# A change to a kernel

A Trainium2 kernel in raw Bass. Each change is traced through the code before it is run; then its result is given, and at the end why.

## The inputs

From the reference program:

~~~python
D_MODEL = 1024
BATCH = 1
SEQ = 512
DEPTH = 2
POOL_GROUPS = 4
POOL_WINDOWS = (2, 4, 8, 16)
POOL_WIDTH = 3 * D_MODEL // 8
POOL_GROUP_DIM = POOL_WIDTH // POOL_GROUPS
CONV_WIDTH = 3 * D_MODEL // 8
HEAD_DIM = 64
DIL_CONFIGS = ((128, 1), (512, 4), (2048, 16))
HEADS_PER_GROUP = 4
ATTN_HEADS = HEADS_PER_GROUP * len(DIL_CONFIGS)
ATTN_WIDTH = ATTN_HEADS * HEAD_DIM
ATTN_OUT_WIDTH = HEADS_PER_GROUP * HEAD_DIM
ROT_DIM = HEAD_DIM // 4
ROPE_THETA = 500000.0
QUERY_BLOCK = 128
N_BRANCHES = 3
IN_SPLITS = (POOL_WIDTH, CONV_WIDTH, CONV_WIDTH, CONV_WIDTH, ATTN_WIDTH, ATTN_WIDTH, ATTN_WIDTH, N_BRANCHES * D_MODEL)
IN_WIDTH = POOL_WIDTH + 3 * CONV_WIDTH + 3 * ATTN_WIDTH + N_BRANCHES * D_MODEL
MEM_LEN = 256
MEM_HEADS = 4
MEM_HEAD_DIM = D_MODEL // 8
MEM_WIDTH = MEM_HEADS * MEM_HEAD_DIM
D_FF = ((8 * D_MODEL // 3 + 127) // 128) * 128
CONV_K = 3
RMS_EPS = 1e-6
GRID_W = 64
CTX_LEN = 256
ROPE_THETA_2 = 10000.0
ROPE_FREQS = HEAD_DIM // 4
A_HEADS = 8
def setup_inputs(seed=0):
    out = dict(first_inputs(seed))
    for name, value in second_inputs(seed + 1).items():
        if name != "x":
            out[name + "_2"] = value
    return out
def setup_inputs(seed=0):
    import zlib
    import numpy as np
    out = dict(_drawn_inputs(seed))
    spreads = {}
    factors = {'b_mod_2': 2.853,
     'norm_g_2': 4.641,
     'qk_norm_a_2': 8.0,
     'diff_lambda_2': 5.485,
     'diff_subln_2': 8.0,
     'sink_c_2': 8.0,
     'rpb_d_2': 8.0}
    for name, (base, spread) in spreads.items():
        noise = np.random.default_rng([zlib.crc32(name.encode()), seed]).standard_normal(out[name].shape)
        drawn = base * np.exp(spread * noise) if base else spread * noise
        out[name] = __import__('jax').numpy.asarray(drawn.astype(out[name].dtype))
    for name, factor in factors.items():
        out[name] = (out[name] * factor).astype(out[name].dtype)
    return out
~~~

## The kernel

This version passes the check below. Parts that the changes do not touch are left out, as marked.

~~~python
from contextlib import ExitStack, contextmanager
import concourse.bass as bass
from concourse import mybir
ALU = mybir.AluOpType
ACT = mybir.ActivationFunctionType
AX = mybir.AxisListType
F32 = mybir.dt.float32
F32R = mybir.dt.float32r
I32 = mybir.dt.int32
P = 128
DEPTH = 2
D = 1024
KB = D // P
T = 512
TC = 256
TA = T + TC
# ... lines 17 to 39 left out
MOD_CHUNK = 6
MOD_LAYER = MOD_CHUNK * KB
# ... lines 42 to 59 left out
    def at(self, name, more=0):
        return self.n[name] + more + self.var[name]
    def add(self, name, k=1):
        self.n[name] += k
# ... lines 64 to 75 left out
def build(nc, stream, modw, crow, x, mem, params1, positions, consts, poolw, masks, ctx, params2, small2, rope2, band, rpb, out):
    with ExitStack() as stack:
# ... lines 78 to 80 left out
        def place(name, shape, dt=F32, at=None):
# ... lines 82 to 93 left out
        ONES = place("ONES", [P, P])
# ... lines 95 to 110 left out
        SQ = place("SQ", [P, 2, TA], at=S0)
        ACC = place("ACC", [P, TA], at=S0 + 2 * TA)
        RS = place("RS", [P, TA], at=S0 + 3 * TA)
        TMP = place("TMP", [P, 2, TA], at=S0 + 4 * TA)
        Z = top[0]
# ... lines 116 to 118 left out
        Y = place("Y", [P, KB, T], at=Z)
# ... lines 120 to 167 left out
        def place2(name, shape, dt=F32):
# ... lines 169 to 207 left out
        Y2 = place("Y2", [P, KB, TA], at=at_u2 + 2 * KB * TA)
# ... lines 209 to 212 left out
        PS = stack.enter_context(nc.psum_tensor("PS", [P, 8, T], F32))
        FLAT = PS[:].rearrange("p b n -> p (b n)")
# ... lines 215 to 249 left out
        def turned_of(k):
            par = k % 2
            if plain(k):
# ... lines 253 to 257 left out
                c0 = T if all_keys(k) else 0
# ... lines 259 to 324 left out
        def bank(b, n=T):
            return PS[:, b, 0:n]
# ... lines 327 to 329 left out
        taken = [sem("taken0"), sem("taken1")]
# ... lines 331 to 333 left out
        x_ready, sq_ready, sq_taken = sem("x_ready"), sem("sq_ready"), sem("sq_taken")
# ... lines 335 to 345 left out
        crow_in, crow_ready, mod_used = sem("crow_in"), sem("crow_ready"), sem("mod_used")
        lam_ready, y_squared = sem("lam_ready"), sem("y_squared")
# ... lines 348 to 374 left out
        def _(sp):
            sp.dma_start(ONES[:], consts[:, P:2 * P]).then_inc(ones_in, 16)
# ... lines 377 to 404 left out
        def _(pool):
            for l in range(DEPTH):
                before_up = (l + 1) * UNITS_1 - DOWN_UNITS * KB - 2 * FF
                if l:
                    pool.wait_ge(mod_used, l * MOD_LAYER)
                pool.wait_ge(units_done, before_up - 2 * HEADS - KB)
                for v in range(2):
                    pool.dma_start(CROW[v][:], crow[v * D:(v + 1) * D].partition_broadcast(P)).then_inc(crow_in, 16)
                pool.wait_ge(units_done, before_up + 1)
                for u in range(MOD_LAYER):
                    if u >= 2:
                        pool.wait_ge(mod_used, l * MOD_LAYER + u - 1)
                    pool.dma_start(MODW[u % 2][:], modw[l * MOD_LAYER + u, :, :]).then_inc(modw_in[u % 2], 16)
            def keep_low(dst, src, hi, n):
                pool.wait_ge(kept_high, n)
                nc.gpsimd.tensor_tensor(dst, src, hi.bitcast(F32), ALU.subtract).then_inc(kept_low, 1)
# ... lines 421 to 451 left out
            def zero_outputs(l):
                pool.wait_ge(x_ready, KB * (DEPTH * 3 + 2 * l + 1))
                nc.gpsimd.memset(Y2[:], 0.0).then_inc(y_zero, 1)
# ... lines 455 to 484 left out
        def _(pe):
# ... lines 486 to 496 left out
            def set_in(p):
                pe.wait_ge(taken[p], m.at(f"use{p}", 1))
                m.add(f"use{p}")
            def sets_idle():
                for p in range(2):
                    pe.wait_ge(taken[p], m.at(f"use{p}", 1))
            def chunk(hi, lo, n=T, ready=False):
                slot = unit_in()
                set_in(slot)
                for k in range(KB):
# ... lines 507 to 509 left out
                    last = products(bank(3 * slot, n), slot, k, hi[:, k, 0:n], lo[:, k, 0:n], k == 0, k == KB - 1)
                unit_out(last)
            def chunk_pair(hi, lo):
                slots = [(m.n["units"] + x) % SLOTS for x in range(2)]
                keep_clock(16)
# ... lines 515 to 517 left out
                for k in range(KB + LAG):
                    if k < KB:
                        m.add("lo")
                        pe.wait_ge(lo_ready, m.at("lo"))
                        last = products(bank(3 * slots[0]), slots[0], k, hi[:, k, :], lo[:, k, :], k == 0, k == KB - 1)
                        if k == KB - 1:
                            unit_out(last)
                    if k >= LAG:
                        last = products(bank(3 * slots[1]), slots[1], k - LAG, hi[:, k - LAG, :], lo[:, k - LAG, :], k == LAG, k == KB + LAG - 1)
                unit_out(last)
# ... lines 528 to 540 stand in the diff
                for k in range(KB):
                    m.add("sq")
                    pe.wait_ge(sq_ready, m.at("sq"))
                    for c0 in range(0, n, T):
                        c1 = min(c0 + T, n)
                        last = nc.tensor.matmul(FLAT[:, 6 * T + c0:6 * T + c1], ONES[:], SQ[:, k % 2, c0:c1], start=k == 0, stop=k == KB - 1,
                                                skip_group_check=True)
# ... lines 548 to 573 left out
            def memory_sums():
                for k in range(KB):
                    m.add("sq")
                    pe.wait_ge(sq_ready, m.at("sq"))
                    nc.tensor.matmul(FLAT[:, 6 * T:6 * T + TC], ONES[:], MEM_SQ[:, k, :], start=k == 0, stop=k == KB - 1).then_inc(sq_summed, 1)
# ... lines 579 to 581 left out
            for l in range(DEPTH):
# ... lines 583 to 599 left out
                def v_transposed(c):
                    for b in range(4):
                        v = U[:, C_V + c, :]
                        src = v[:, b * P:(b + 1) * P] if c < 2 else v.rearrange("p (i r) -> p r i", r=4)[:, b, :]
# ... lines 604 to 648 left out
                def gate_unit(bk, before=0, halfway=None):
                    slot = unit_in()
                    if m.n["gate"] > before:
                        pe.wait_ge(gate_taken, m.at("gate", -before))
# ... lines 653 to 730 left out
                m.add("merge", KB)
                chunk(MHI, MLO, ready=True)
# ... lines 733 to 739 stand in the diff
                for _ in range(KB):
                    chunk(NHI, NLO, TC)
                statistics(T)
# ... lines 743 to 770 left out
                for _ in range(HEADS):
                    slot = unit_in()
                    set_in(slot)
# ... lines 774 to 781 stand in the diff
                    chunk(HHI, HLO)
                    chunk(HHI, HLO)
# ... lines 784 to 786 left out
                with m.loop(pe, KB // 2, units=2 * DOWN_UNITS, use0=1, use1=1):
                    for p in range(2):
                        set_in(p)
                        for k in range(FF):
                            if k % KB == 0:
                                slot = unit_in()
                            last = products(bank(3 * p), slot, k % KB, FHI[:, k, :], FLO[:, k, :], k == 0, k == FF - 1)
                            if k % KB == KB - 1 or k == FF - 1:
                                unit_out(last)
                statistics(T)
                if l < DEPTH - 1:
                    sum_squares(T)
            def chunk2(hi, lo, full, ready=False):
                slot = unit_in()
                set_in(slot)
                parts = ((bank(3 * slot), slice(0, T)), (bank(3 * slot + 1, TC), slice(T, TA)))[:2 if full else 1]
                for k in range(KB):
# ... lines 804 to 807 left out
                    for o, c in parts:
                        nc.tensor.matmul(o, WH[:, slot, w], hi[:, k, c], start=k == 0, stop=False, skip_group_check=True)
                        nc.tensor.matmul(o, WH[:, slot, w], lo[:, k, c], start=False, stop=False, skip_group_check=True)
                    for o, c in parts:
                        last = nc.tensor.matmul(o, WL[:, slot, w], hi[:, k, c], start=False, stop=k == KB - 1, skip_group_check=True)
                unit_out(last)
            def chunk2_pair(hi, lo, fulls):
                slots = [(m.n["units"] + x) % SLOTS for x in range(2)]
                keep_clock(16)
# ... lines 817 to 819 left out
                def part(x, k):
                    parts = ((bank(3 * slots[x]), slice(0, T)), (bank(3 * slots[x] + 1, TC), slice(T, TA)))[:2 if fulls[x] else 1]
                    w = slice(k * P, (k + 1) * P)
                    for o, c in parts:
                        nc.tensor.matmul(o, WH[:, slots[x], w], hi[:, k, c], start=k == 0, stop=False, skip_group_check=True)
# ... lines 825 to 1044 left out
            for l in range(DEPTH):
# ... lines 1046 to 1065 left out
                else:
                    def first_out(k):
                        if k >= 4:
                            pe.wait_ge(pair_out_low, 4 * (k + 1))
                        return products(bank(3 * slot), slot, k, H2HI[:, k, 0:T], H2LO[:, k, 0:T], k == 0, k == KB - 1)
# ... lines 1071 to 1081 left out
                statistics(TA if full else T)
# ... lines 1083 to 1087 left out
                chunk2_pair(H2HI, H2LO, (full, full))
                chunks2(KB - 2, H2HI, H2LO, full)
                quarter_down()
# ... lines 1091 to 1097 stand in the diff
            A = nc.scalar.activation
            def unit_wait():
                m.add("units")
                act.wait_ge(units_done, m.at("units"))
                return (m.n["units"] - 1) % SLOTS
            def split_high():
                s, d = m.n["w"] % RAW_SLOTS, m.n["w"] % SLOTS
                m.add(f"lap{s}")
                m.add("w")
                act.wait_ge(landed[s], m.at(f"lap{s}") * 16)
                if m.n["w"] > SLOTS:
                    act.wait_ge(units_done, m.at("w", -SLOTS))
                A(WH[:, d, :], RAW[:, s, :], ACT.Copy).then_inc(high_split, 1)
            def take(dst, n=T):
                p = unit_wait()
                m.add(f"use{p}")
                A(dst, PS[:, 3 * p:3 * p + 1, 0:n], ACT.Copy).then_inc(taken[p], 1)
                split_high()
            def square_slot(k):
# ... lines 1117 to 1129 stand in the diff
                        act.wait_ge(sq_summed, m.at("sum", k - 1))
                    src(k, SQ[:, k % 2, :], n)
                m.add("sum", KB)
            def inverse_root(dst, src):
                A(dst, src, ACT.Ln, bias=COL[:, 0:1])
                act.drain()
                return A(dst, dst, ACT.Exp, scale=-0.5)
            def root(n, dst=None, src=None, summed=False):
# ... lines 1138 to 1141 left out
                    act.wait_ge(stat_done, m.at("stat"))
                inverse_root(RS[:, 0:n] if dst is None else dst, FLAT[:, 6 * T:6 * T + n] if src is None else src).then_inc(root_ready, 1)
# ... lines 1144 to 1152 stand in the diff
                A(dst[:, 0:n], X[:, k, :], ACT.Square, scale=D ** -0.5).then_inc(sq_ready, 1)
            def high(dst, src, sem_=None):
                m.add("val")
                act.wait_ge(val_ready, m.at("val"))
                A(dst, src, ACT.Copy).then_inc(hi_ready, 1)
# ... lines 1158 to 1160 left out
            def attention(count, kblocks, source, scale, p):
                n_keys = kblocks * P
                def exps(n):
                    m.add("max")
                    act.wait_ge(max_ready, m.at("max"))
                    A(p(n)[:, 0:n_keys], source(n), ACT.Exp, bias=MX[:, 2 + n % 2:3 + n % 2], scale=scale,
                      accum_out=DEN[:, n % 4:n % 4 + 1]).then_inc(exp_done, 1)
                exps(0)
                for n in range(count):
# ... lines 1170 to 1173 left out
                    A(PTS[:, n % 2, 0:n_keys], FLAT[:, 4 * T:4 * T + n_keys], ACT.Copy).then_inc(pts_ready, 1)
            def of_x0(k, dst, n):
                if k % 2 == 0:
                    act.wait_ge(x_part[k // 2], 16)
                A(dst[:, 0:n], X[:, k, :], ACT.Square, scale=D ** -0.5).then_inc(sq_ready, 1)
            def memory_squares():
                act.wait_ge(mem_in, 16)
                for k in range(KB):
                    A(MEM_SQ[:, k, :], MEM[:, k, :], ACT.Square, scale=D ** -0.5).then_inc(sq_ready, 1)
# ... lines 1183 to 1193 left out
            for l in range(DEPTH):
# ... lines 1195 to 1201 left out
                if l == 0:
                    memory_root()
                    act.wait_ge(ang_ready, 1)
                    A(RT[:], SIN[:], ACT.Sin, scale=0.5).then_inc(sin_ready, 1)
# ... lines 1206 to 1209 left out
                def v_copied(c):
                    m.add("vt")
                    act.wait_ge(vt_done, m.at("vt"))
                    A(U[:, C_V + c, :], bank((5, 6, 7, 1, 2, 3)[c]), ACT.Copy).then_inc(vt_ready, 1)
                for c in range(C_V - 2, MIX_IN):
# ... lines 1215 to 1218 left out
                    if c == C_V + 1:
                        for d in range(POOL):
                            m.add("mixed")
                            act.wait_ge(pool_mixed, m.at("mixed"))
                            A(BHI[:, d, :], bank((1, 2, 4)[d]), ACT.Identity, scale=PL[:, C_SCALE + d:C_SCALE + d + 1]).then_inc(hi_ready, 1)
                    if C_V + 2 <= c < MIX_IN - 1:
                        v_copied(c - C_V - 2)
                def gate(dst, bk):
                    unit_wait()
                    A(dst, bank(bk), ACT.Tanh, scale=0.5).then_inc(gate_taken, 1)
# ... lines 1229 to 1234 left out
                for q in range(3 * KB):
# ... lines 1236 to 1248 left out
                    if q % 2 == 0 and 2 <= q <= 16:
# ... lines 1250 to 1256 left out
                        for half in range(2):
                            A(PB[:, half, :], PB[:, half, :], ACT.Copy, scale=MX[:, 4 + half:5 + half]).then_inc(exp_done, 1)
                    if q % 2 and 3 <= q <= 17:
                        for half in range(2):
                            m.add("pt")
                            act.wait_ge(pt_done, m.at("pt"))
                            A(PTS[:, half, :], FLAT[:, 2 * half * T:2 * half * T + TA], ACT.Copy).then_inc(pts_ready, 1)
                    if q in (11, 19):
# ... lines 1265 to 1267 left out
                        A(BHI[:, 2 * POOL + jj, :].rearrange("p (i r) -> p r i", r=4), bank(7).rearrange("p (r i) -> p r i", r=4),
                          ACT.Copy).then_inc(hi_ready, 1)
# ... lines 1270 to 1276 left out
                def merged_high(i):
                    m.add("merge")
                    act.wait_ge(merge_done, m.at("merge"))
                    A(MHI[:, i, :], MT[:, i % 2, :], ACT.Copy, scale=0.5).then_inc(hi_ready, 1)
                for i in range(KB):
# ... lines 1282 to 1284 left out
                    if i == 0:
                        unit_passed()
# ... lines 1287 to 1295 stand in the diff
                for c in range(HEADS):
                    take(QM[:, c:c + 1, :])
                for c in range(2):
                    m.add("vt")
                    act.wait_ge(vt_done, m.at("vt"))
                    A(VM[:, c, :], bank(4 + c), ACT.Copy).then_inc(vt_ready, 1)
                attention(16, 2, lambda n: FLAT[:, 2 * (n % 2) * T:2 * (n % 2) * T + TC], P ** -0.5, plain_probs)
                for hh in range(HEADS):
                    m.add("otd")
                    act.wait_ge(ot_done, m.at("otd"))
                    A(OMHI[:, hh, :], bank(hh), ACT.Copy).then_inc(hi_ready, 1)
                def of_mo(k, dst, n):
                    if k % 2 == 0:
# ... lines 1309 to 1321 stand in the diff
                act.preload_act_table(ACT.Silu)
                m.add("crow", 2)
# ... lines 1324 to 1326 left out
                with m.loop(act, FF // 2, units=4, use0=2, use1=2, conv=2, **QUAD) as i:
                    for b in range(2):
# ... lines 1329 to 1333 left out
                        split_high()
                        m.add("use1")
                        act.wait_ge(taken[1], m.at("use1", 1))
                        A(FHI[:, bass.ds(2 * i + b, 1), :], FT[:, 0:1, :], ACT.Copy).then_inc(hi_ready, 1)
                def of_down(k, dst, n):
                    for part in range(DOWN_UNITS):
                        unit_wait()
# ... lines 1341 to 1356 stand in the diff
            act.dma_start(SM[:], small2.partition_broadcast(P)).then_inc(in2, 16)
            act.dma_start(HEAD_ONES, params2[:, PAR2_N:PAR2_N + P]).then_inc(in2, 16)
# ... lines 1359 to 1361 left out
            def squares_x(full, ctx_first):
                for k in range(KB):
                    if k >= 2:
                        act.wait_ge(sq_summed, m.at("sum", k - 1))
                    dst = SQ[:, k % 2, :]
                    m.add("x")
                    if ctx_first:
                        A(dst[:, T:TA], CTX[:, k, :], ACT.Square, scale=D ** -0.5)
                    act.wait_ge(x_ready, m.at("x"))
                    if full and not ctx_first:
                        A(dst[:, T:TA], CTX[:, k, :], ACT.Square, scale=D ** -0.5)
                    A(dst[:, 0:T], X[:, k, :], ACT.Square, scale=D ** -0.5).then_inc(sq_ready, 1)
# ... lines 1374 to 1381 left out
            def take2(dst, scale):
                p = unit_wait()
                m.add(f"use{p}")
                A(dst, FLAT[:, 3 * p * T:3 * p * T + TA].unsqueeze(1), ACT.Identity if scale else ACT.Copy, scale=HD ** -0.5 if scale else 1.0).then_inc(taken[p], 1)
                split_high()
            def attention_full():
                def keep(what, j):
                    held, c = keep_of(what, j)
                    A(held, U2[:, c, :], ACT.Copy).then_inc(full_kept, 1)
# ... lines 1391 to 1395 left out
                def turned_high(n):
                    act.wait_ge(full_turned, n + 1)
                    A(TURNED[n].into(PTF), TURNED[n].source(), ACT.Copy).then_inc(full_high, 1)
                def sub_output(k):
# ... lines 1400 to 1403 left out
                    A(SUB_SQ[j][:, q], PS[:, 7, 0:2 * P], ACT.Square, scale=P ** -0.5).then_inc(full_out, 1)
# ... lines 1405 to 1410 left out
                for k in range(-1, FULL_PAIRS + 3):
# ... lines 1412 to 1414 left out
                    if 2 <= k <= 25:
                        act.wait_ge(full_spread, k - 1)
                        A(FULL_NORM[:, k % 2, :], PS[:, 7, 2 * P:3 * P], ACT.Copy).then_inc(full_norm, 1)
# ... lines 1418 to 1441 left out
                for j in range(4):
                    A(SUB_ROOT[j], SUB_ROOT[j], ACT.Exp, scale=-0.5).then_inc(sub_root, 1)
                for j in range(4):
                    act.wait_ge(sub_val, j + 1)
                    A(H2HI[:, 4 + j, :], SUB_O[j], ACT.Copy).then_inc(sub_high, 1)
# ... lines 1447 to 1451 left out
            def attention_pairs():
                def keep(dst, chunk):
                    A(dst, U2[:, chunk, :], ACT.Copy).then_inc(kept_high, 1)
# ... lines 1455 to 1461 left out
                def turned_out(k, h):
                    act.wait_ge(pair_turned, 2 * k + h + 1)
                    n, at = pair_keys(k), pair_turned_at(h, 0)
                    A(PTF[:, k % 2, 0:n // P, h, :], FLAT[:, at:at + n].rearrange("p (b n) -> p b n", n=P), ACT.Copy).then_inc(pair_copied, 1)
                def norm_out(k):
                    act.wait_ge(pair_spread, k + 1)
                    A(PAIR_NORM[:, k % 2, :], PS[:, 7, 2 * P:3 * P], ACT.Copy).then_inc(pair_norm, 1)
# ... lines 1469 to 1490 left out
            def v_to_tokens(c):
                m.add("vt")
                act.wait_ge(vt_done, m.at("vt"))
                A(U2[:, c, :], FLAT[:, 6 * T:6 * T + TA], ACT.Copy).then_inc(vt_ready, 1)
            def head_squares(c):
# ... lines 1496 to 1498 left out
                A(SQ[:, c % 2, :], U2[:, c, :], ACT.Square, scale=HD ** -0.5).then_inc(hsq_ready, 1)
# ... lines 1500 to 1504 left out
            for l in range(DEPTH):
# ... lines 1506 to 1517 left out
                for t, c in enumerate(IN_ORDER):
# ... lines 1519 to 1528 left out
                    if t in (STAGED_AT, STAGED_AT + 1):
                        c = 4 * (t - STAGED_AT)
                        if l == 0:
                            held, _ = keep_of("qk"[t - STAGED_AT], 0)
                            A(held, U2[:, c, :], ACT.Copy).then_inc(full_kept, 1)
                        else:
                            n = TA if c else T
                            A((PAIR_KH if c else PAIR_QH)[0], U2[:, c, 0:n], ACT.Copy).then_inc(kept_high, 1)
                if l == 0:
                    attention_full()
                else:
                    attention_pairs()
# ... lines 1541 to 1552 stand in the diff
                def hidden_high():
                    with m.loop(act, KB // 4, units=4, use0=2, use1=2, val=4, **QUAD) as i:
                        for c in range(4):
                            p = unit_wait()
                            m.add(f"use{p}")
                            A(TMP[:, p, 0:n2], FLAT[:, 3 * p * T:3 * p * T + n2], ACT.Relu).then_inc(relu_ready, 1)
                            split_high()
                            m.add("val")
                            act.wait_ge(val_ready, m.at("val"))
                            A(GHI[:, bass.ds(4 * i + c, 1), 0:n2], TMP[:, p:p + 1, 0:n2], ACT.Copy).then_inc(hi_ready, 1)
                with m.loop(act, QUARTERS - 1, units=2 * KB, use0=KB, use1=KB, val=KB, w=2 * KB, **{name: 2 * KB // RAW_SLOTS for name in RAW_LAPS}):
                    hidden_high()
                    with m.loop(act, KB // 4, units=4, **QUAD):
                        for _ in range(4):
                            unit_wait()
                            split_high()
                    m.add("use0", KB // 2)
                    m.add("use1", KB // 2)
# ... lines 1571 to 1583 stand in the diff
            TT = nc.vector.tensor_tensor
            def TTR(out, in0, in1, scale, init, op0, op1, accum):
                nc.vector.tensor_tensor_reduce(out=out, in0=in0, in1=in1, scale=scale, scalar=init, op0=op0, op1=op1, accum_out=accum)
            TS = nc.vector.tensor_scalar
            STT = nc.vector.scalar_tensor_tensor
            def split_low():
                s, d = m.n["w"] % RAW_SLOTS, m.n["w"] % SLOTS
                m.add(f"lap{s}")
                m.add("w")
                dve.wait_ge(high_split, m.at("w"))
# ... lines 1594 to 1601 stand in the diff
                arrived(k)
                if k == 1:
                    TT(ACC[:, 0:n], SQ[:, 0, 0:n], SQ[:, 1, 0:n], ALU.add).then_inc(sq_taken, 1)
                else:
                    TT(ACC[:, 0:n], ACC[:, 0:n], SQ[:, k % 2, 0:n], ALU.add).then_inc(sq_taken, 1)
            def sq_arrived(k):
                m.add("sq", 2 if k == 1 else 1)
                dve.wait_ge(sq_ready, m.at("sq"))
# ... lines 1610 to 1617 stand in the diff
                dve.sem_inc(passed, 1)
            def low(dst, src, hi):
                m.add("hi")
                dve.wait_ge(hi_ready, m.at("hi"))
                TT(dst, src, hi.bitcast(F32), ALU.subtract).then_inc(lo_ready, 1)
# ... lines 1623 to 1629 left out
            def residual(gain, add, between=None):
                for k in range(0, KB, 2):
                    for b in (k, k + 1):
                        STT(Y[:, b, :], Y[:, b, :], par(gain + b), RS[:, 0:T], ALU.mult, ALU.mult)
                    dve.drain()
                    for b in (k, k + 1):
                        TT(X[:, b, :], X[:, b, :], Y[:, b, :], ALU.add).then_inc(x_ready, 1)
                    if k and add:
                        for b in (k - 2, k - 1):
                            add_squares(b, T, sq_arrived)
                    if between is not None:
# ... lines 1641 to 1646 left out
            def attention(count, keys, maximum, scale, dv, dst):
# ... lines 1648 to 1653 left out
                def maxima(n):
# ... lines 1655 to 1659 left out
                    TS(MX[:, 2 + n % 2:3 + n % 2], MX[:, 1:2], -scale, None, ALU.mult).then_inc(max_ready, 1)
# ... lines 1661 to 1669 left out
            nc.vector.memset(MX[:], 0.0).then_inc(taken[0], 1)
            nc.vector.memset(DEN[:], 0.0).then_inc(taken[1], 1)
# ... lines 1672 to 1699 left out
            for l in range(DEPTH):
# ... lines 1701 to 1703 left out
                use = {0: m.n["use0"], 1: m.n["use1"]}
                first = m.n["w"] - SPLIT_AHEAD
                def chunk_in(c):
                    m.n[f"use{c % 2}"] = use[c % 2] + c // 2 + 1
                    dve.wait_ge(taken[c % 2], m.at(f"use{c % 2}", 1))
# ... lines 1709 to 1766 left out
                for c in range(POOL):
                    m.add("hi")
                    dve.wait_ge(hi_ready, m.at("hi"))
                    STT(BLO[:, c, :], bank((1, 2, 4)[c]), par(C_SCALE + c), BHI[:, c, :].bitcast(F32), ALU.mult, ALU.subtract).then_inc(lo_ready, 1)
# ... lines 1771 to 1788 left out
                def pool_and_conv_merged(i):
# ... lines 1790 to 1794 left out
                    STT(MERGE[:], GATE[:, 1, :], 1.0, bank(4 + i % 3), ALU.add, ALU.mult).then_inc(ab_taken, 1)
# ... lines 1796 to 1822 left out
                split_low()
                for i in range(KB):
                    m.add("gate")
                    m.add("units")
                    if i == 0:
                        split_low()
# ... lines 1829 to 1831 left out
                    STT(MT[:, i % 2, :], GATE[:, i % 2, :], 1.0, bank((0, 1, 2, 3, 4, 5, 1, 2)[i]), ALU.add, ALU.mult)
                    dve.drain()
                    TT(MT[:, i % 2, :], MT[:, i % 2, :], PART[:, i, :], ALU.add).then_inc(merge_done, 1)
                    split_low()
# ... lines 1836 to 1838 left out
                    if i == 2:
                        split_low()
                        m.add("units")
                    dve.drain()
# ... lines 1843 to 1859 stand in the diff
                m.add("units", KB + KB)
                root_inverse(T)
                norm_apply(G_MEM)
                for _ in range(HEADS):
                    split_low()
                m.add("use0", 2)
                m.add("use1", 2)
                m.add("units", HEADS)
                def maximum_m(n):
                    c0 = 2 * (n % 2) * T
                    nc.vector.reduce_max(MX[:, 1:2], FLAT[:, c0:c0 + TC], AX.X)
                attention(16, 2, maximum_m, P ** -0.5, P, lambda n: OM[:, n % 4, (n // 4) * P:(n // 4 + 1) * P])
# ... lines 1872 to 1889 stand in the diff
                dve.drain()
                nc.vector.memset(UA[:, 0, 0:8], 0.0)
                m.add("crow", 2)
                def modulation(u, v, s):
# ... lines 1894 to 1897 left out
                    TTR(MODW[s][:] if v else FLAT[:, 6 * T:6 * T + D], MODW[s][:], CROW[v][:], 1.0, 0.0, ALU.mult, ALU.add, MODT[:, s, v:v + 1])
                    if v == 1:
                        dve.drain().then_inc(mod_used, 1)
                        nc.vector.tensor_copy(MODL[:, u, :], MODT[:, s:s + 1, :])
                dve.wait_ge(crow_ready, m.at("crow"))
                with m.loop(dve, FF // 2, use0=2, use1=2, units=4, silu=2, hi=2, modw0=1, modw1=1, **QUAD) as i:
                    for b in range(2):
                        j = 2 * i + b
                        m.add("use0")
                        dve.wait_ge(taken[0], m.at("use0", 1))
# ... lines 1908 to 1912 left out
                        split_low()
# ... lines 1914 to 1918 left out
                        TT(FT[:, 0, :], FC[:, 0, :], bank(3), ALU.mult).then_inc(taken[1], 1)
                        m.add("use1")
                        split_low()
# ... lines 1922 to 1926 left out
                for k in range(KB):
                    for part in range(DOWN_UNITS - (k == KB - 1)):
                        split_low()
                        for _ in range(1 + (part == 0 and (k < MOD_LAYER - FF - DOWN_UNITS * KB or k == KB - 1))):
                            for v in range(2):
# ... lines 1932 to 1938 stand in the diff
                post(G_FFNP, None, l == DEPTH - 1)
            dve.drain()
# ... lines 1941 to 1979 left out
            def residual2(l, part, full):
                for k in range(0, KB, 2):
                    for b in (k, k + 1):
                        for v, c in spans(full):
                            STT(Y2[:, b, c], Y2[:, b, c], MOD[:, l * MODS + part * KB + b, v:v + 1], RS[:, c], ALU.mult, ALU.mult)
                    dve.drain()
                    for b in (k, k + 1):
# ... lines 1987 to 1992 stand in the diff
                dve.sem_inc(passed, 1)
                nc.vector.stream_shuffle(RT2[:], u, [(i + 16) % 32 for i in range(32)])
# ... lines 1995 to 2054 left out
            def attention_pairs():
                def maximum(k, h):
# ... lines 2057 to 2067 left out
                    c0 = 2 * h * T
# ... lines 2069 to 2097 left out
            for l in range(DEPTH):
# ... lines 2099 to 2106 left out
                use = {0: m.n["use0"], 1: m.n["use1"]}
                for t, c in enumerate(IN_ORDER):
# ... lines 2109 to 2115 left out
                    if c in (range(5) if l else range(6, 14)):
                        m.n[f"use{t % 2}"] = use[t % 2] + t // 2 + 1
                        dve.wait_ge(taken[t % 2], m.at(f"use{t % 2}", 1))
# ... lines 2119 to 2129 left out
                for p in range(2):
                    m.n[f"use{p}"] = use[p] + IN2 // 2
                    dve.wait_ge(taken[p], m.at(f"use{p}", 1))
# ... lines 2133 to 2136 left out
                else:
                    attention_pairs()
# ... lines 2139 to 2147 stand in the diff
                dve.wait_ge(y_zero, l + 1)
                def hidden_squared():
                    with m.loop(dve, KB // 4, units=4, use0=2, use1=2, relu=4, hi=4, **QUAD) as i:
                        for c in range(4):
                            p = c % 2
                            m.add("units")
                            m.add(f"use{p}")
                            m.add("relu")
                            dve.wait_ge(relu_ready, m.at("relu"))
                            STT(TMP[:, p, 0:n2], FLAT[:, 3 * p * T:3 * p * T + n2], 0.0, TMP[:, p, 0:n2], ALU.max, ALU.mult).then_inc(taken[p], 1)
                            dve.drain().then_inc(val_ready, 1)
                            split_low()
# ... lines 2160 to 2164 left out
                def output_added(k, p):
                    m.add("units")
                    m.add(f"use{p}")
                    dve.wait_ge(units_done, m.at("units"))
                    y = Y2[:, k, 0:n2]
                    TT(y, y, FLAT[:, 3 * p * T:3 * p * T + n2].unsqueeze(1), ALU.add).then_inc(taken[p], 1)
                def y_square_arrived(k):
                    dve.wait_ge(y_squared, l * KB + k + 1)
                with m.loop(dve, QUARTERS - 1, units=2 * KB, use0=KB, use1=KB, relu=KB, hi=KB, w=2 * KB, **{name: 2 * KB // RAW_SLOTS for name in RAW_LAPS}):
                    hidden_squared()
                    with m.loop(dve, KB // 4, units=4, use0=2, use1=2, **QUAD) as i:
                        for c in range(4):
                            output_added(bass.ds(4 * i + c, 1), c % 2)
                            split_low()
                    dve.drain()
                hidden_squared()
                for k in range(KB):
                    output_added(slice(k, k + 1), k % 2)
                    if k < KB - 1:
                        split_low()
# ... lines 2185 to 2194 stand in the diff
    from concourse.bass_utils import run_bass_kernel_spmd
    a = {k: np.asarray(v) for k, v in inputs.items()}
# ... lines 2197 to 2301 left out
~~~

## The check

Each version is built for the chip and then run in the instruction-level simulator with its race detector on. The run must end, and the outputs must be finite and agree with the reference within bounds. A version can fail by a data race, a semaphore race, a deadlock, NaN or inf, wrong values, a read of memory that it has not written, or a refusal by the build. The simulator fills memory that was never written with NaN and refuses most reads of bytes that still belong to an earlier tile.

## Change 1, to the kernel above

~~~diff
--- before.py
+++ after.py
@@ -528,13 +528,26 @@
             def keep_clock(count):
                 for _ in range(count):
                     nc.tensor.matmul(bank(5, P), ONES[:], IDENT[:], start=True, stop=True)
-            def statistics(n):
-                keep_clock(8)
-                m.add("sqt", KB - 1)
-                pe.wait_ge(sq_taken, m.at("sqt"))
+            def summed_over(src, n, start, stop):
                 for c0 in range(0, n, T):
                     c1 = min(c0 + T, n)
-                    last = nc.tensor.matmul(FLAT[:, 6 * T + c0:6 * T + c1], ONES[:], ACC[:, c0:c1], start=True, stop=True)
+                    last = nc.tensor.matmul(FLAT[:, 6 * T + c0:6 * T + c1], ONES[:], src[:, c0:c1], start=start, stop=stop,
+                                            skip_group_check=True)
+                return last
+            def statistics(n, direct=1, last_square=None):
+                m.add("sqt", KB - 1 - direct)
+                pe.wait_ge(sq_taken, m.at("sqt"))
+                summed_over(ACC, n, True, False)
+                keep_clock(8)
+                if last_square is None:
+                    m.add("sq", KB - direct)
+                for j in range(direct, 0, -1):
+                    if last_square is None:
+                        m.add("sq")
+                        pe.wait_ge(sq_ready, m.at("sq"))
+                    else:
+                        pe.wait_ge(y_squared, last_square)
+                    last = summed_over(SQ[:, (KB - j) % 2, :], n, False, j == 1)
                 last.then_inc(stat_done, 1)
             def sum_squares(n, clock=18):
                 keep_clock(clock)
@@ -733,7 +746,6 @@
                 for _ in range(KB - 1):
                     chunk(MHI, MLO)
                 statistics(T)
-                m.add("sq", KB)
                 m.add("max", 16)
                 m.add("mem", KB)
                 pe.wait_ge(mem_ready, m.at("mem"))
@@ -774,8 +786,7 @@
                     for b in range(KB):
                         last = products(bank(3 * slot + b // 4), slot, b, OMHI[:, b % 4, :], OMLO[:, b % 4, :], b % 4 == 0, b % 4 == 3)
                     unit_out(last)
-                m.add("sq", KB // 2)
-                statistics(T)
+                statistics(T, 2)
                 sum_squares(T)
                 chunk_pair(HHI, HLO)
                 with m.loop(pe, FF - 1, units=2, use0=1, use1=1):
@@ -1091,7 +1102,7 @@
                 with m.loop(pe, QUARTERS - 1, units=2 * KB, use0=KB, use1=KB, lo=KB):
                     chunks2(KB, H2HI, H2LO, full)
                     quarter_down()
-                statistics(TA if full else T)
+                statistics(TA if full else T, 1, (l + 1) * KB)
         @block.scalar
         def _(act):
             m = Marks(*MARKS)
@@ -1117,13 +1128,13 @@
                 if k >= 2:
                     act.wait_ge(sq_taken, m.at("sqt", max(1, k - 2)))
                 return SQ[:, k % 2, :]
-            def squares(src, n, before=None):
+            def squares(src, n, before=None, direct=1):
                 for k in range(KB):
                     if before is not None:
                         before(k)
                     dst = square_slot(k)
                     src(k, dst, n)
-                m.add("sqt", KB - 1)
+                m.add("sqt", KB - 1 - direct)
             def squares_summed(src, n):
                 for k in range(KB):
                     if k >= 2:
@@ -1144,9 +1155,10 @@
             def of_y(k, dst, n):
                 p = unit_wait()
                 m.add(f"use{p}")
-                A(Y[:, k, :], bank(3 * p), ACT.Copy)
-                A(dst[:, 0:n], bank(3 * p), ACT.Square, scale=D ** -0.5).then_inc(taken[p], 1)
-                split_high()
+                A(dst[:, 0:n], bank(3 * p), ACT.Square, scale=D ** -0.5).then_inc(sq_ready, 1)
+                A(Y[:, k, :], bank(3 * p), ACT.Copy).then_inc(taken[p], 1)
+                if k < KB - 1:
+                    split_high()
             def of_x(k, dst, n):
                 m.add("x")
                 act.wait_ge(x_ready, m.at("x"))
@@ -1287,9 +1299,10 @@
                     merged_high(i)
                     if i == 2:
                         unit_passed()
+                act.preload_act_table_set("natural_log_exp_and_others")
                 squares(of_y, T)
-                act.preload_act_table_set("natural_log_exp_and_others")
                 root(T)
+                split_high()
                 squares(of_x, T, before=lambda k: take(KV[:, k:k + 1, :], TC))
                 root(T)
                 norm_high()
@@ -1309,13 +1322,15 @@
                         p = unit_wait()
                         m.add(f"use{p}")
                     p = (m.n["units"] - 1) % SLOTS
-                    A(Y[:, k, :], bank(3 * p + k % 2), ACT.Copy)
-                    sq = A(dst[:, 0:n], bank(3 * p + k % 2), ACT.Square, scale=D ** -0.5)
-                    sq.then_inc(taken[p] if k % 2 else sq_ready, 1)
+                    A(dst[:, 0:n], bank(3 * p + k % 2), ACT.Square, scale=D ** -0.5).then_inc(sq_ready, 1)
                     if k % 2:
-                        split_high()
-                squares(of_mo, T)
+                        A(Y[:, k - 1, :], bank(3 * p), ACT.Copy)
+                        A(Y[:, k, :], bank(3 * p + 1), ACT.Copy).then_inc(taken[p], 1)
+                        if k < KB - 1:
+                            split_high()
+                squares(of_mo, T, direct=2)
                 root(T)
+                split_high()
                 squares_summed(of_x, T)
                 root(T, summed=True)
                 norm_high()
@@ -1341,16 +1356,15 @@
                         if k < KB - 1 or part < DOWN_UNITS - 1:
                             split_high()
                     m.add(f"use{k % 2}")
-                    A(Y[:, k, :], bank(3 * (k % 2)), ACT.Copy)
-                    A(dst[:, 0:n], bank(3 * (k % 2)), ACT.Square, scale=D ** -0.5).then_inc(taken[k % 2], 1)
-                    if k == KB - 1:
-                        split_high()
+                    A(dst[:, 0:n], bank(3 * (k % 2)), ACT.Square, scale=D ** -0.5).then_inc(sq_ready, 1)
+                    A(Y[:, k, :], bank(3 * (k % 2)), ACT.Copy).then_inc(taken[k % 2], 1)
                 if l == DEPTH - 1:
                     act.dma_start(CTX[:], ctx).then_inc(ctx_in, 16)
                     act.dma_start(PAR2[:], params2[:, 0:PAR2_N]).then_inc(ctx_in, 16)
+                act.preload_act_table_set("natural_log_exp_and_others")
                 squares(of_down, T)
-                act.preload_act_table_set("natural_log_exp_and_others")
                 root(T)
+                split_high()
                 if l < DEPTH - 1:
                     squares_summed(of_x, T)
                     root(T, summed=True)
@@ -1541,12 +1555,14 @@
                 def of_y2(k, dst, n):
                     p = unit_wait()
                     m.add(f"use{p}")
-                    A(Y2[:, k, 0:n], FLAT[:, 3 * p * T:3 * p * T + n], ACT.Copy)
-                    A(dst[:, 0:n], FLAT[:, 3 * p * T:3 * p * T + n], ACT.Square, scale=D ** -0.5).then_inc(taken[p], 1)
-                    split_high()
+                    A(dst[:, 0:n], FLAT[:, 3 * p * T:3 * p * T + n], ACT.Square, scale=D ** -0.5).then_inc(sq_ready, 1)
+                    A(Y2[:, k, 0:n], FLAT[:, 3 * p * T:3 * p * T + n], ACT.Copy).then_inc(taken[p], 1)
+                    if k < KB - 1:
+                        split_high()
                 n2 = TA if full else T
                 squares(of_y2, n2)
                 root(n2)
+                split_high()
                 squares_x(full, False)
                 root(n2, summed=True)
                 norm_high2(l, 3, full)
@@ -1571,13 +1587,15 @@
                 hidden_high()
                 for k in range(KB):
                     p = unit_wait()
-                    split_high()
+                    if k < KB - 1:
+                        split_high()
                     m.add(f"use{p}")
                     dst = square_slot(k)
                     act.wait_ge(taken[p], m.at(f"use{p}", 1))
                     A(dst[:, 0:n2], Y2[:, k, 0:n2], ACT.Square, scale=D ** -0.5).then_inc(y_squared, 1)
-                m.add("sqt", KB - 1)
+                m.add("sqt", KB - 2)
                 root(n2)
+                split_high()
         @block.vector
         def _(dve):
             m = Marks(*MARKS)
@@ -1594,8 +1612,11 @@
                 TT(WL[:, d, :], RAW[:, s, :], WH[:, d, :].bitcast(F32), ALU.subtract).then_inc(split_ready, 1)
             def par(c):
                 return PL[:, c:c + 1]
-            def add_squares(k, n, arrived):
+            def add_squares(k, n, arrived, direct=1):
                 if k == 0:
+                    return
+                if k >= KB - direct:
+                    arrived(k)
                     return
                 if k > 1:
                     dve.drain()
@@ -1610,8 +1631,11 @@
             def y_arrived(k):
                 for j in ((0, 1) if k == 1 else (k,)):
                     m.add(f"use{j % 2}")
-                for p in range(2) if k == 1 else (k % 2,):
-                    dve.wait_ge(taken[p], m.at(f"use{p}", 1))
+                if k < KB - 1:
+                    sq_arrived(k)
+                else:
+                    m.add("sq")
+                    dve.wait_ge(taken[k % 2], m.at(f"use{k % 2}", 1))
             def root_inverse(n):
                 m.add("root")
                 dve.wait_ge(root_ready, m.at("root"))
@@ -1843,17 +1867,20 @@
                 def post(gain, next_gain, last=False):
                     root_inverse(T)
                     residual(gain, False)
+                    split_low()
                     if not last:
                         root_inverse(T)
                     if next_gain is not None:
                         norm_apply(next_gain)
                 for k in range(KB):
                     add_squares(k, T, y_arrived)
-                    split_low()
+                    if k < KB - 1:
+                        split_low()
                 root_inverse(T)
                 def split_two():
                     for _ in range(2):
                         split_low()
+                split_low()
                 residual(G_MIXP, True, between=split_two)
                 m.add("use0", 4)
                 m.add("use1", 4)
@@ -1872,18 +1899,17 @@
                 for hh in range(HEADS):
                     low(OMLO[:, hh, :], bank(hh), OMHI[:, hh, :])
                 def mo_arrived(k):
-                    if k == 1:
-                        m.add("sq")
-                        dve.wait_ge(sq_ready, m.at("sq"))
                     if k % 2:
                         m.add(f"use{k // 2 % 2}")
-                        dve.wait_ge(taken[k // 2 % 2], m.at(f"use{k // 2 % 2}", 1))
+                    if k < KB - 2:
+                        sq_arrived(k)
                     else:
                         m.add("sq")
-                        dve.wait_ge(sq_ready, m.at("sq"))
+                    if k == KB - 1:
+                        dve.wait_ge(taken[1], m.at("use1", 1))
                 for k in range(KB):
-                    add_squares(k, T, mo_arrived)
-                    if k % 2:
+                    add_squares(k, T, mo_arrived, 2)
+                    if k % 2 and k < KB - 1:
                         split_low()
                 m.add("units", HEADS)
                 post(G_MEMP, G_FFN)
@@ -1932,7 +1958,6 @@
                                 modulation(slice(u, u + 1), v, u % 2)
                             u += 1
                     add_squares(k, T, y_arrived)
-                split_low()
                 assert u == MOD_LAYER, u
                 dve.drain()
                 nc.vector.tensor_copy(MOD[:, l * MOD_LAYER:(l + 1) * MOD_LAYER, :], MODL[:])
@@ -1987,6 +2012,7 @@
                         for v, c in spans(full):
                             last = TT(xpart(v)[:, b, :], xpart(v)[:, b, :], Y2[:, b, c], ALU.add)
                         last.then_inc(x_ready, 1)
+                m.add("sq", KB)
                 dve.drain()
             def turn(c):
                 u = U2[:, c, 0:T]
@@ -2139,9 +2165,11 @@
                 m.add("units", KB)
                 for k in range(KB):
                     add_squares(k, n2, y_arrived)
-                    split_low()
+                    if k < KB - 1:
+                        split_low()
                 root_inverse(n2)
                 residual2(l, 2, full)
+                split_low()
                 root_inverse(n2)
                 norm_apply2(l, 3, full)
                 dve.drain()
@@ -2185,10 +2213,10 @@
                     if k:
                         add_squares(k - 1, n2, y_square_arrived)
                 add_squares(KB - 1, n2, y_square_arrived)
-                split_low()
                 dve.drain()
                 root_inverse(n2)
                 residual2(l, 5, full)
+                split_low()
 def kernel(**inputs):
     import numpy as np
     import concourse.bacc as bacc
~~~

### Trace

1. Hunks in diff order.
 - `summed_over`, `statistics`: the ACC product opens the group in bank 6 (also bank 7 for TA), then `keep_clock` (bank 5), then the last one or two SQ slots are added directly. Waits: `sq_taken` (fewer), `sq_ready` or `y_squared`.
 - PE: `m.add("sq", KB)` and `m.add("sq", KB // 2)` removed; `statistics(T, 2)`; the last call gets `(l + 1) * KB`.
 - ACT `squares`: `sqt` grows by `KB - 1 - direct`. `of_y`, `of_mo`, `of_down`, `of_y2`: Square first (`sq_ready`), then Copy (`taken`). The last `split_high` moves behind `root`. Table preloads move ahead.
 - DVE `add_squares` stops `direct` blocks early; `y_arrived`, `mo_arrived` wait on `sq_ready`; the last `split_low` moves, into `post` or behind `residual2`; `residual2` counts `sq` by KB.

2. Does the ACC count agree on three engines? With direct=1, DVE adds at k=1 to 6, which is 6 increments of `sq_taken`. PE adds `KB - 1 - direct` = 6, and ACT adds 6. With direct=2 the adds are k=1 to 5, giving 5, and PE and ACT both use 5. The final section of layer l has 6, `m.add("sqt", KB - 2)` = 6, and PE 6. The three agree.

3. Are SQ slots overwritten early? `square_slot` waits `max(1, k - 2)`: k=2 waits for 1 (blocks 0 and 1 summed), k=4 waits for 2, and k=7 waits for 5, the add of block 5, which shared slot 1. With direct=2 the fifth add exists. PE reads slot `(8 - 1) % 2` = 1 for block 7, and for direct=2 slot 0 (block 6), then slot 1. The next Square into these slots follows `root` on ACT, whose `act.wait_ge(stat_done, m.at("stat"))` follows the last PE read. Nothing overlaps in SQ.

4. Does PE's `sq` count match? Mix: 7+1=8 for `of_y`. Memory norm: 8 for `of_x`, replacing the removed KB. Memory output: 6+1+1=8, where `of_mo` now increments 8 times rather than 4. Down: 8 for `of_down`. Second half: 8 for `of_y2`. The last section waits `y_squared` at 8(l+1) and leaves `sq` alone. The counts match on the printed lines.

5. DVE's `sq`: `y_arrived` adds 2 at k=1, 1 each for k=2 to 6, and 1 at k=7, so 8. `mo_arrived` adds 2 at k=1, one for each of k=2 to 5, and one each for 6 and 7, also 8. `residual2` adds 8 for the `squares_x` that follows it. How `residual` counts with `add` false is left out, so the second-half base cannot be confirmed here.

6. Accumulation in bank 6: ACC with `start=True`, then SQ with `start=False`. `keep_clock` with `start=True` lies between, but writes `bank(5, P)`. The Trainium skill says a first-matmul flag clears bits only in the bank of its output, so bank 6's bits stay. For TA, bank 7 has its own start. The group itself is sound if no other engine touches bank 6 between.

7. Moved splits: mix has seven in the loop, one after `root`; DVE has seven and one before `residual`. Memory output has three plus one on both. Down has 3·8−1=23 plus one on ACT, and 23 plus the one in `post` on DVE. The moved one prepares a later unit, after statistics on PE. It does not feed the statistics that `root` awaits, so no cycle shows in printed lines.

8. Does another engine touch bank 6 while statistics is open? The down loop on DVE calls `modulation`, which holds `TTR(MODW[s][:] if v else FLAT[:, 6 * T:6 * T + D], ...)`. For v=0 its discard output is FLAT columns 3072 to 4095, which is all of banks 6 and 7 on 128 partitions. So these DVE writes need ordering against PE's sum into bank 6.

9. The DVE down loop, with FF=22 (2816/128) and DOWN_UNITS=3. At k=0, parts 0 to 2 run with 2, 1, 1 modulations (k < 48−22−24 = 2), then `add_squares(0)` returns. At k=6, there are 3 modulations, then `add_squares(6)` makes the sixth `sq_taken` increment. At k=7, part 0 runs `split_low` and 2 modulations (`k == KB - 1`), and part 1 runs `split_low` and 1 modulation. Only then comes `add_squares(7)`, which now takes `if k >= KB - direct`, waits and returns with no increment. The total is 8+24+... resolved: 4+4+5·3+3 = 26 = 48−22, as the assert demands.

10. PE side. Before the change statistics waited for 7 increments, and the seventh was the add of k=7, behind every modulation in DVE's order. That wait also guarded bank 6. After the change, `pe.wait_ge(sq_taken, m.at("sqt"))` is met by the sixth, made at k=6, before the three k=7 modulations. Then `summed_over(ACC, n, True, False)` writes `FLAT[:, 6 * T + c0:6 * T + c1]` with c0=0, c1=512, all of bank 6.

11. Does another wait hold PE until those TTRs end? PE's own last down units need split weights, and DVE's k=7 `split_low` calls stand before the modulations of their part. The last split inside this loop, part 1, precedes part 1's modulation, so even a dependence on it would not cover that v=0 TTR. The following wait on `sq_ready` is fed by ACT Squares, and it stands after the ACC matmul anyway. Lines 1894 to 1897 are left out; a wait on DVE there could delay the TTR further, but PE consults nothing of it in the printed statistics.

12. Could the reverse order hold, DVE waiting for PE? The k=7 modulations precede DVE's `y_arrived(7)` and `root_inverse`, so no printed DVE wait ahead of them follows PE's sum. The two accesses are unordered in both directions. The Trainium skill says a TensorE write and a VectorE write to one bank and quadrant at once is a collision error. If DVE writes between the ACC matmul and the SQ matmul, the partial sum becomes modulation products and the scale RS is wrong.

13. Remaining places. The up-loop modulations also write banks 6 and 7, but no statistics is open there. Mix, memory and second-half statistics have no such DVE scratch in printed lines. `y_arrived(7)` waits `taken[1]`, and `root_inverse` follows ACT's Copies, so Y is written before `residual`.

14. Weighing: slots, `sqt`, PE's `sq` and the splits close. The lost seventh `sq_taken` increment leaves bank 6 open to DVE's k=7 modulation scratch in the first layer's down section. The race is unordered on every schedule, and wrong values would only follow from it. The forecast is a data race on PSUM bank 6, between PE's ACC sum and DVE's TTR output.

Verdict before the run: it fails with a data race (chance of passing: 6 in 100).

### Result

The version failed with a data race.

~~~text
PsumBankConflict: PSUM bank conflict (core 0): PE WRITE(PS) and the earlier DVE WRITE(PS) both use PSUM bank 6, partitions 0-31, and nothing orders them: the earlier instruction is DVE instruction #938 and engine PE is only synchronized with DVE instructions through #932.
Prior Instruction I-18573 : DVE TENSOR_TENSOR_REDUCE out=[dt.float32@PS_set+3072:[[4096, 128], [1, 1024]], dt.float32@MODT_63_set:[[4, 128], [1, 1]]] in=[dt.float32@MODW0_82_set:[[1024, 128], [1, 1024]], dt.float32@CROW0_80_set:[[1024, 128], [1, 1024]], 0, 1] isa_opcode=174 verify=True op_name=TENSOR_TENSOR_REDUCE rd1_en=True subdim=0 shape=CustomDveShape.TTSS imm2=0.0 row=2 perf_max=0 stateful=False 
Current Instruction I-3736 :  PE Matmult wait:S[sq_taken]>=23 out=[dt.float32@PS_set+3072:[[4096, 128], [1, 512]]] in=[dt.float32@ACC_66_set:[[768, 128], [1, 512]], dt.float32@ONES_53_set:[[128, 128], [1, 128]]] start_tensor_calc=True stop_tensor_calc=False tile_size=(128, 128) tile_position=(0, 0) 
~~~

## Trying a fix

Steps 8 to 12 found it: DVE #938 is a TTR into `PS+3072`, and PE, synchronized through #932, waits `sq_taken>=23` (6+6+5+6), the add of block 6. PE must await all `MOD_LAYER` modulations; `mod_used`, raised behind both TTRs of each, counts them.

~~~diff
--- before.py
+++ after.py
@@ -805,4 +805,5 @@
                             if k % KB == KB - 1 or k == FF - 1:
                                 unit_out(last)
+                pe.wait_ge(mod_used, (l + 1) * MOD_LAYER)
                 statistics(T)
                 if l < DEPTH - 1:
~~~

The count is 22 in the up loop plus 26 in the down loop, 48 a layer, and each `mod_used` increment stands on a drain behind its TTRs. The k=7 modulations need splits of finished units and Pool's loads, not the statistics, so no cycle arises. The old seventh `sq_taken` wait was at least as strict. The remaining risk is DVE's `sq` base in the second half, which rests on left-out lines of `residual`; it likely adds KB there. Chance of passing: 88 in 100.

The patched version passed the check.

The run confirms that the added wait closes the race under the check; the patched version was not run on a chip. It cures the fault. Given up is the overlap of the ACC sum, and of the `keep_clock` products behind it, with the k=7 modulations. Moving those modulations ahead of `add_squares(6)` is another place to mend, which was not run. The forecast's reading of `residual` guesses at left-out lines; the pass fits it without proving it.

## Why change 1 failed

A semaphore wait covers what is ordered before the counted increment: where the increment is on a compute instruction or a drain, the compute that stands before it on the signalling engine, and what that engine had waited for by then. It covers nothing that stands only behind the increment. Before the change the seventh increment of the down section, made by `add_squares(7)`, stood behind every modulation of the layer, so it guarded bank 6 as well as ACC.

A chip would be exposed too: the Trainium skill's PSUM page reports a collision error for a TensorE write with a VectorE write to one bank and quadrant (this kernel on a chip: not run).

The trace in hindsight. The forecast was right, and steps 8 to 10 decided it. The recount of step 9 holds: 4+4+15+3 = 26 = 48−22. Step 1's list of moved `split_low` calls is incomplete: the one in the mix section goes to just before `residual(G_MIXP, ...)`, neither into `post` nor behind `residual2`, as step 7 has it.

Step 11 leaned on left-out `modulation` lines for a possible DVE wait; the message settles that nothing ordered the pair. Step 5's doubt about the second-half `sq` base also rests on left-out lines; the failing run does not settle it, while the patched version, which keeps that code, passed. Step 12's wrong RS was not seen in any run.

To carry over. When a change lowers the count an engine waits for on a semaphore, list what stands on the signalling engine between the increment now counted and the dropped one, including scratch writes to the PSUM bank used next. Each access there that conflicts with what the waiting engine does next needs another ordering.
